# A change to a kernel

A Trainium2 kernel in raw Bass. Each change is traced through the code before it is run; then its result is given, and at the end why.

## The inputs

From the reference program:

~~~python
D_MODEL = 2048
BATCH = 1
SEQ = 256
DEPTH = 1
MIX_WIDTH = D_MODEL
DIFF_WIDTH = MIX_WIDTH // 2
MLA_WIDTH = MIX_WIDTH - DIFF_WIDTH
DIFF_HEAD_DIM = 64
DIFF_V_DIM = 2 * DIFF_HEAD_DIM
DIFF_HEADS = DIFF_WIDTH // DIFF_V_DIM
DIFF_ROT_DIM = DIFF_HEAD_DIM // 4
ROPE_THETA = 500000.0
LAMBDA_INIT_STD = 0.1
MLA_V_DIM = 128
MLA_HEADS = MLA_WIDTH // MLA_V_DIM
MLA_NOPE_DIM = 128
MLA_ROPE_DIM = 64
MLA_ROPE_THETA = 10000.0
Q_LORA_RANK = D_MODEL // 4
KV_LORA_RANK = D_MODEL // 8
D_FF = 4 * D_MODEL
Q_BLOCK = 128
NORM_EPS = 1e-6
N_MOD = 6
DIFF_Q_COLS = DIFF_HEADS * 2 * DIFF_HEAD_DIM
DIFF_K_COLS = DIFF_HEADS * 2 * DIFF_HEAD_DIM
DIFF_V_COLS = DIFF_HEADS * DIFF_V_DIM
IN_COLS = DIFF_Q_COLS + DIFF_K_COLS + DIFF_V_COLS + Q_LORA_RANK + KV_LORA_RANK + MLA_ROPE_DIM
FOX_HEADS = 8
FOX_HEAD_DIM = 128
FOX_WIDTH = FOX_HEADS * FOX_HEAD_DIM
NSA_HEADS = 8
NSA_KV_GROUPS = 2
NSA_HPG = NSA_HEADS // NSA_KV_GROUPS
NSA_QK_DIM = 192
NSA_V_DIM = 128
CMP_BLOCK = 32
def setup_inputs(seed=0):
    out = dict(first_inputs(seed))
    for name, value in second_inputs(seed + 1).items():
        if name != "x":
            out[name + "_2"] = value
    return out
def setup_inputs(seed=0):
    import zlib
    import numpy as np
    out = dict(_drawn_inputs(seed))
    spreads = {}
    factors = {'g_norm_mix': 8.0,
     'lambda_q1': 200.0,
     'lambda_k1': 64.0,
     'lambda_q2': 8.0,
     'lambda_k2': 8.0,
     'g_diff_sub': 6.597,
     'g_q_a': 8.0,
     'g_kv_a': 8.0,
     'g_norm_ffn': 3.283,
     'norm_attn_2': 5.527,
     'fox_f_bias_2': 64.0,
     'fox_q_gain_2': 8.0,
     'fox_k_gain_2': 8.0,
     'nsa_q_gain_2': 8.0,
     'nsa_kc_gain_2': 8.0,
     'nsa_ks_gain_2': 8.0,
     'nsa_kw_gain_2': 8.0,
     'cmp_pe_k_2': 8.0,
     'cmp_pe_v_2': 42.794,
     'norm_ffn_2': 4.033}
    for name, (base, spread) in spreads.items():
        noise = np.random.default_rng([zlib.crc32(name.encode()), seed]).standard_normal(out[name].shape)
        drawn = base * np.exp(spread * noise) if base else spread * noise
        out[name] = __import__('jax').numpy.asarray(drawn.astype(out[name].dtype))
    for name, factor in factors.items():
        out[name] = (out[name] * factor).astype(out[name].dtype)
    return out
~~~

## The kernel

This version passes the check below. Parts that the changes do not touch are left out, as marked.

~~~python
from contextlib import ExitStack
import numpy as np
import concourse.bass as bass
from concourse import mybir
F32 = mybir.dt.float32
F32R = mybir.dt.float32r
I32 = mybir.dt.int32
U8 = mybir.dt.uint8
ACT = mybir.ActivationFunctionType
ALU = mybir.AluOpType
AX = mybir.AxisListType.X
P = 128
D = 2048
KD = D // P
T = 256
NT = T // P
CW = 512
# ... lines 18 to 20 left out
HEADS = 8
# ... lines 22 to 64 left out
class At:
    def __init__(self, k, m=0, i=0):
        self.k, self.m, self.i = k, m, i
    def __add__(self, d):
        return At(self.k + d, self.m, self.i)
    def times(self, f, base=0):
        return At(self.k * f + base, self.m * f, self.i)
    def slot(self, ring):
        assert self.m % ring == 0
        return self.k % ring
    def round(self, ring):
        return At(self.k // ring, self.m // ring, self.i)
    def val(self, d=0):
        return self.i * self.m + (self.k + d) if self.m else self.k + d
    def known(self):
        return self.m == 0
class Counts:
    def __init__(self):
        self.load = self.half = self.acc = 0
# ... lines 84 to 90 left out
def chunk_loop(eng, total, uniform, body, enter=None, leave=None):
# ... lines 92 to 104 left out
def build(nc, A, out):
    ctx = ExitStack()
    with ctx:
        sems = {}
        def S(name):
            if name not in sems:
                sems[name] = ctx.enter_context(nc.semaphore(name))
            return sems[name]
# ... lines 113 to 131 left out
        mxs = sb("mxs", [P, 64])
# ... lines 133 to 147 left out
        h_hi = place("h_hi", [P, KD, T], F32R, 88)
        h_lo = place("h_lo", [P, KD, T], F32R, 104)
# ... lines 150 to 180 left out
        pm = [place(f"pm{b}", [P, NT, T], F32, 16 + 2 * b) for b in range(2)]
# ... lines 182 to 249 left out
        acc = [ctx.enter_context(nc.psum_tensor(f"acc{b}", [P, NT, CW], F32)) for b in range(2)]
# ... lines 251 to 275 left out
        first_half, first_load, first_mac, at, half = [], {}, {}, 0, 0
# ... lines 277 to 307 left out
        acc_free = [S(f"acc_free{b}") for b in range(2)]
# ... lines 309 to 323 left out
        def load_chunk(ring, w, row0, col, width, nk, h, L, between=None):
            for q in range(-(-nk // 4)):
                k = min(4, nk - 4 * q)
                src = w[row0 + CW * q:row0 + CW * q + P * k, bass.ds(col, width)].rearrange("(k p) n -> p k n", p=P)
                ring(L, raw[:, L.slot(RING), 0:k, 0:width], src, lo_done, h + min(2 * q + 2, -(-nk // 2)))
                L = L + 1
                if between and between(q, L):
                    L = L + 1
        def split_hi(act, h, L, j, dst, src):
            if j == 0:
                act.wait_ge(raw_loaded[L.slot(RING)], L.round(RING).times(16).val(16))
            if not h.known() or h.k >= RING:
                act.wait_ge(half_used, h.val(1 - RING))
            nc.scalar.activation(dst, src, ACT.Copy).then_inc(hi_done, 1)
        def split_lo(dve, h, dst, src, hi):
            dve.wait_ge(hi_done, h.val(1))
            nc.vector.tensor_tensor(dst, src, hi.bitcast(F32), ALU.subtract).then_inc(lo_done, 1)
        def half_places(h, L, j, k, width):
            return (w_hi[:, h.slot(RING), 0:k, 0:width], w_lo[:, h.slot(RING), 0:k, 0:width],
                    raw[:, L.slot(RING), 2 * j:2 * j + k, 0:width])
        def mac_after(nk, macs, at_end=False):
            nl = -(-nk // 4)
# ... lines 346 to 364 stand in the diff
                    after(j)
        def pe_half(pe, h, b, j, nk, width, st_hi, st_lo):
            pe.wait_ge(lo_done, h.val(1))
            slot = h.slot(RING)
            for kt in range(2 * j, min(2 * j + 2, nk)):
                for n, (st, w) in enumerate(((st_hi, w_hi), (st_hi, w_lo), (st_lo, w_hi))):
                    for t in range(NT):
                        last = nc.tensor.matmul(acc[b][:, t, 0:width], st[:, kt, t * P:(t + 1) * P],
# ... lines 373 to 383 stand in the diff
                if after:
                    after(j)
        def pe_transposes(pe, use, blocks):
            b, r = use.slot(2), use.round(2)
            if not r.known() or r.k:
# ... lines 389 to 395 left out
        def tp_wait(eng, use):
            eng.wait_ge(tp_full[use.slot(2)], use.round(2).val(1))
# ... lines 398 to 400 left out
        def _(sp):
# ... lines 402 to 404 left out
            macs_so_far = 0
# ... lines 406 to 409 left out
            def ada_loads(count):
                nonlocal macs_so_far
                for _ in range(count):
                    ada(At(macs_so_far), At(n.load))
                    n.load += 1
                    macs_so_far += 1
            def weights(w, chunks, nk, row0=0, col0=0, uniform=None, widths={}, macs=0, macs_at_end=False):
                nonlocal macs_so_far
                nh, nl = -(-nk // 2), -(-nk // 4) + macs
                def chunk(c):
                    where = mac_after(nk, macs, macs_at_end and c.known() and c.k == 0)
                    def between(q, L):
                        if q in where:
                            ada(c.times(macs, macs_so_far) + where.index(q), L)
                            return True
                    load_chunk(ring, w, row0, c.times(CW, col0).val(), widths.get(c.k, CW) if c.known() else CW, nk,
                               c.times(nh, n.half), c.times(nl, n.load), between)
                chunk_loop(sp, chunks, chunks if uniform is None else uniform, chunk,
                           lambda i: ring.enter(i, {lo_done.name: 2 * nh, mac_done.name: 2 * macs}), ring.leave)
                n.half += nh * chunks
                n.load += nl * chunks
                macs_so_far += macs * chunks
# ... lines 432 to 440 left out
            for nth in range(len(FIRST)):
                if nth == 1:
                    gate_bias(GATE_M, 1)
                name, col, width, nk = first_part(nth)
                for q in range(-(-nk // 4)):
                    L, k = At(n.load + first_load[nth, q]), min(4, nk - 4 * q)
                    src = A[name][0][CW * q:CW * q + P * k, col:col + width].rearrange("(k p) n -> p k n", p=P)
                    ring(L, raw[:, L.slot(RING), 0:k, 0:width], src, lo_done,
                         At(n.half + first_half[nth] + min(2 * q + 2, nk // 2)))
                    if (nth, q) in first_mac:
                        ada(At(macs_so_far), At(n.load + first_mac[nth, q]))
                        macs_so_far += 1
            n.load += FIRST_LOADS
            n.half += FIRST_HALVES
            weights(A["w_out"][0], 4, KD, macs=4)
# ... lines 456 to 465 left out
            def compress_load(q):
                L, done = At(n.load + 2 * q + 1), At(n.half + 4 * q + 4)
# ... lines 468 to 550 left out
        def _(act):
# ... lines 552 to 595 left out
            def scaled(tag, chunks):
                for c in chunks:
# ... lines 598 to 637 left out
            def first_chunk(prepare, piece, rest=None):
                def after(j):
# ... lines 640 to 645 left out
                    elif j > 3:
                        piece(j - 2)
                        if j == KD // 2 - 1:
                            piece(j - 1)
# ... lines 650 to 656 stand in the diff
                        if c.known() and c.k == 0:
                            if first:
                                first(j)
                        elif j == min(1, nh - 1):
                            drain(c + -1)
                        elif j == 3 and late:
                            late(c + -1)
                        if c.known() and c.k in during:
# ... lines 665 to 671 stand in the diff
                    if late:
                        late(At(chunks - 1))
                n.half += nh * chunks
                n.load += nl * chunks
                n.acc += chunks
            def copy_out(dst, nk, widths={}, rstd=None):
                nh, half0, acc0 = -(-nk // 2), n.half, n.acc
                def drain(c):
                    w = widths.get(c.k, CW) if c.known() else CW
                    act.wait_ge(half_used, c.times(nh, half0).val(nh))
                    a = c + acc0
                    nc.scalar.activation(dst[:, 0, bass.ds(c.times(CW).val(), w)], acc[a.slot(2)][:, 0, 0:w],
                                         ACT.Copy, scale=1.0 if rstd is None else rstd).then_inc(acc_free[a.slot(2)], 1)
                return drain
            def gained_hi(tag, first_use, gain0):
                def piece(p):
                    bank, _ = tp_wait(act, At(first_use + p))
                    for kk in range(2):
                        k = 2 * p + kk
                        last = nc.scalar.activation(h_hi[:, k, :], bank[:, kk * T:(kk + 1) * T], ACT.Copy,
# ... lines 692 to 698 left out
            n.load = 2 * KD
# ... lines 700 to 715 left out
            def drained(nth):
                name, col, width, nk = first_part(nth)
                dst = {"w_in": proj, "w_q_b": q_tok, "w_kv_b": kv_tok}[name]
                act.wait_ge(half_used, n.half + first_half[nth] + nk // 2)
                for t in range(NT):
                    nc.scalar.activation(dst[:, t, col:col + width], acc[nth % 2][:, t, 0:width], ACT.Copy).then_inc(
                        acc_free[nth % 2], 1)
# ... lines 723 to 726 left out
            def latent_squares(lo, width, col, nth):
                act.wait_ge(acc_free[nth % 2], 2 * (nth // 2) + 2)
                for t in range(NT):
                    last = nc.scalar.activation(unread_l[:, 0:width], proj[:, t, lo:lo + width], ACT.Square,
# ... lines 731 to 771 left out
            def first_step(g):
# ... lines 773 to 782 left out
                elif g == 13:
                    act.wait_ge(S("lambda_dots"), 1)
                    nc.scalar.activation(lamb[:, 2:4], lamb[:, 0:2], ACT.Exp).then_inc(S("lambda_exp"), 1)
# ... lines 786 to 817 left out
            for nth in range(len(FIRST)):
                name, col, width, nk = first_part(nth)
                for j in range(nk // 2):
                    g = first_half[nth] + j
                    h, L = At(n.half + g), At(n.load + first_load[nth, j // 2])
                    hi, lo, src = half_places(h, L, j % 2, 2, width)
                    split_hi(act, h, L, j % 2, hi, src)
# ... lines 825 to 828 left out
            nc.scalar.activation(krT[64:P, :], bank[64:P, 0:T], ACT.Copy).then_inc(free, 1)
            head_squares(7)
            head_std(1)
            n.half += FIRST_HALVES
# ... lines 833 to 840 stand in the diff
                        nc.scalar.activation(dst[:, 2 * pair:2 * pair + 2, :].rearrange("p a b -> p (a b)"), bank[:], ACT.Copy,
                                             scale=MLA_SCALE).then_inc(free, 1)
                bank, free = tp_wait(act, At(use + u))
# ... lines 844 to 849 stand in the diff
                                     ACT.Copy).then_inc(free, 1)
            use += 17
            o1_piece = split_piece(oT, h_hi, "o1")
            def gate_rows(gate, q):
                bank, free = tp_wait(act, At(use + q))
                nc.scalar.activation(gate[:, q * CW:(q + 1) * CW], bank[:], ACT.Copy).then_inc(free, 1)
            for i in range(HEADS + 1):
                if i < HEADS:
# ... lines 858 to 864 stand in the diff
                    for q in (2 * i, 2 * i + 1):
# ... lines 866 to 871 stand in the diff
                    if h >= 2:
                        act.wait_ge(S("mla_pv"), h - 1)
# ... lines 874 to 879 stand in the diff
                    act.wait_ge(S("mla_o"), HEADS)
                if 1 <= j < 5:
                    o1_piece(j + 3)
            def squares_of_x1(c):
# ... lines 884 to 890 stand in the diff
                if not (c.known() and c.k == 0):
                    tp_wait(act, c.times(2, ff_use - 1))
                a = c + ff_acc
                nc.scalar.activation(relu[:], acc[a.slot(2)][:], ACT.Relu).then_inc(acc_free[a.slot(2)], 2)
# ... lines 895 to 900 left out
            for part in range(2):
                ff_use, ff_half, ff_acc = use + 8 * (part == 0), n.half, n.acc
                weights(8, KD, relu_drain, late=f_hi_out, macs=0 if part else 2, leave_last=True, macs_at_end=part == 0,
# ... lines 904 to 934 left out
                weights(4, HALF1 // P, lambda c: None, first=during_ff2, uniform=0,
                        during={c + 1: during_next(c) for c in range(3)} if part else {})
# ... lines 937 to 959 left out
            def square_part(j):
                if 2 <= j < 6:
                    if j == 2:
                        a = fox_acc + 3
                        act.wait_ge(acc_free[a % 2], 2 * (a // 2) + 2)
# ... lines 965 to 979 left out
            weights(6, KD, fox_drain, uniform=4, during={4: square_part, 5: during_v}, first=first_fox, leave_last=True)
# ... lines 981 to 1010 left out
            def heads_squared(j):
                if 2 <= j < 7:
                    if j == 2:
                        a = nsa_acc + 4
                        act.wait_ge(acc_free[a % 2], 2 * (a // 2) + 2)
# ... lines 1016 to 1050 left out
            weights(7, KD, nsa_out, uniform=0, widths=w6, leave_last=True,
                    first=lambda j: fox_out(At(5)) if j == 1 else None,
                    during={0: during_logits, **{c: during_nsa(c) for c in range(1, 7)}})
# ... lines 1054 to 1073 left out
            def gate_drain(kind, c, dst):
                half_gone(merge_first[kind, c] + 7)
                b = (n.acc + merge_nth[kind, c]) % 2
                for t in range(NT):
                    nc.scalar.activation(dst[:, t, :], acc[b][:, t, :], ACT.Sigmoid,
                                         scale=stat[:, 14 + t:15 + t]).then_inc(acc_free[b], 1)
# ... lines 1080 to 1086 left out
            def compress_step(g):
# ... lines 1088 to 1144 left out
                elif g == 30:
                    act.wait_ge(S("cmp_shifted"), 1)
                    nc.scalar.activation(pc[:, :, :, 0:NB], pc[:, :, :, 0:NB], ACT.Exp).then_inc(S("cmp_exp"), 1)
# ... lines 1148 to 1207 left out
            weights(4, KD, lambda c: None, uniform=0, leave_last=True,
                    late=squares_of_x4, first=last_merged,
                    during={c + 1: pieces_of(c) for c in range(3)})
# ... lines 1211 to 1220 left out
            done = 0
            for g, size in enumerate(GRP2):
                def gate_and_up(j, first):
# ... lines 1224 to 1231 left out
                    def after_up(jj):
                        if jj == 1:
# ... lines 1234 to 1236 left out
                            act.wait_ge(acc_free[a.slot(2)], a.round(2).times(2).val())
# ... lines 1238 to 1243 left out
                def hidden_out(j):
                    for b in range(2):
                        bank, _ = tp_wait(act, j.times(2, use + 2 * done + b))
# ... lines 1247 to 1259 left out
        def _(dve):
# ... lines 1261 to 1297 left out
            macs_so_far = 0
            def mac(m, L):
                position, k = m.k // KD, At(m.k % KD, m.m, m.i)
                a = acc_ada[position]
                dve.wait_ge(raw_loaded[L.slot(RING)], L.round(RING).times(16).val(16))
                w = raw[:, L.slot(RING)].rearrange("p a b -> p (a b)")
                c_k = cT[:, bass.ds(k.val(), 1)]
                if k.known() and k.k == 0 and position in (GATE_M, GATE_F):
                    dve.wait_ge(S("gate_bias"), 16 if position == GATE_M else 32)
                if k.known() and k.k == 0 and position not in (GATE_M, GATE_F):
                    V.tensor_scalar(a[:], w, c_k, None, ALU.mult).then_inc(S("mac_done"), 1)
                else:
                    dve.wait_ge(S("mac_done"), m.val())
                    V.scalar_tensor_tensor(a[:], w, c_k, a[:], ALU.mult, ALU.add).then_inc(S("mac_done"), 1)
# ... lines 1312 to 1316 left out
            def macs(count):
# ... lines 1318 to 1333 left out
            macs(1)
            mod_column(0, 2)
            macs(2 * KD - macs_so_far)
# ... lines 1337 to 1376 left out
            def split_sbuf(src, hi, lo, done):
                link(V.tensor_copy(hi, src))
                V.tensor_tensor(lo, src, hi.bitcast(F32), ALU.subtract).then_inc(done, 1)
            def modulated(tag, first_use):
                def piece(p):
                    u = At(first_use + p)
                    dve.wait_ge(tp_free[u.slot(2)], u.round(2).val(1))
                    split_sbuf(ttmp[p % 2][:], h_hi[:, 2 * p:2 * p + 2, :], h_lo[:, 2 * p:2 * p + 2, :],
# ... lines 1385 to 1392 left out
            def first_chunk(prepare, piece, rest=None):
                def after(j):
# ... lines 1395 to 1400 left out
                    elif j > 3:
                        piece(j - 2)
                        if j == KD // 2 - 1:
                            piece(j - 1)
# ... lines 1405 to 1411 stand in the diff
                    def after(j):
                        if c.known() and c.k == 0:
                            if first:
                                first(j)
                        elif j == min(1, nh - 1):
                            drain(c + -1)
                        elif j == 3 and late:
                            late(c + -1)
                        if c.known() and c.k in during:
                            during[c.k](j)
# ... lines 1422 to 1428 stand in the diff
                    if late:
                        late(At(chunks - 1))
                n.half += nh * chunks
                n.load += nl * chunks
                n.acc += chunks
                macs_so_far += macs * chunks
            def copy_out(dst, nk, widths={}, rstd=None):
                nh, half0, acc0 = -(-nk // 2), n.half, n.acc
                def drain(c):
                    w = widths.get(c.k, CW) if c.known() else CW
# ... lines 1439 to 1441 left out
                    if rstd is None:
                        V.tensor_copy(to, bank).then_inc(acc_free[a.slot(2)], 1)
                    else:
                        V.tensor_scalar(to, bank, rstd, None, ALU.mult).then_inc(acc_free[a.slot(2)], 1)
                return drain
            def gained_lo(tag, first_use, gain0):
                def piece(p):
                    dve.wait_ge(S(tag + "_hi"), p + 1)
                    u = At(first_use + p)
                    for kk in range(2):
                        k = 2 * p + kk
                        last = V.scalar_tensor_tensor(h_lo[:, k, :], tp[u.slot(2)][:, kk * T:(kk + 1) * T],
                                                      vecB[:, gain0 + k:gain0 + k + 1], h_hi[:, k, :].bitcast(F32),
# ... lines 1455 to 1457 left out
            def all_drained(name):
                for b in range(2):
                    dve.wait_ge(acc_free[b], 2 * ((n.acc + 1 - b) // 2))
# ... lines 1461 to 1472 left out
            def rope_part(nth):
                col = first_part(nth)[1]
                dve.wait_ge(acc_free[nth % 2], 2 * (nth // 2) + 2)
# ... lines 1476 to 1491 left out
            def latent_variance(k, width):
                dve.wait_ge(S("lat_squares"), k + 1)
                V.tensor_scalar(stat[:, 2 * k:2 * k + 2], sums[:, 32 + 2 * k:34 + 2 * k], 1.0 / width, EPS,
                                ALU.mult, ALU.add).then_inc(S("lat_var"), 1)
            def latent_scaled(k, lo, width):
                dve.wait_ge(S("lat_std"), k + 1)
                link(V.reciprocal(stat[:, 8 + 2 * k:10 + 2 * k], stat[:, 4 + 2 * k:6 + 2 * k]))
                for t in range(NT):
                    last = V.tensor_scalar(proj[:, t, lo:lo + width], proj[:, t, lo:lo + width],
# ... lines 1501 to 1522 left out
            def head_step(g):
# ... lines 1524 to 1543 left out
                if h is not None:
# ... lines 1545 to 1550 left out
                    dve.wait_ge(free, at.round(2).val(1))
# ... lines 1552 to 1592 left out
            for nth in range(len(FIRST)):
                name, col, width, nk = first_part(nth)
                for j in range(nk // 2):
                    g = first_half[nth] + j
                    h, L = At(n.half + g), At(n.load + first_load[nth, j // 2])
                    hi, lo, src = half_places(h, L, j % 2, 2, width)
                    split_lo(dve, h, lo, src, hi)
                    first_step(g)
                    if (j % 2 == 1 or nk == 2) and (nth, j // 2) in first_mac:
                        mac(At(macs_so_far), At(n.load + first_mac[nth, j // 2]))
                        macs_so_far += 1
            first_use = use
            for nth in (8, 9, 10):
                dve.wait_ge(acc_free[nth % 2], 2 * (nth // 2) + 2)
# ... lines 1607 to 1612 left out
            n.load += FIRST_LOADS
            n.acc += len(FIRST)
            for k in (3, 5, 7, 9, 13, 15):
                bank, free = tp_wait(dve, At(use + k))
                dst, pair, scale = ((qnT, k - 3, MLA_SCALE), (qrT, k - 7, MLA_SCALE), (knT, k - 13, 1.0))[(k > 6) + (k > 10)]
# ... lines 1618 to 1623 stand in the diff
                    h = i - 1
                    dve.wait_ge(S("mla_exp"), i)
                    k = 32 + 2 * h
                    link(V.reciprocal(rcp[:, k:k + 2], sums[:, k:k + 2]))
                    for t in range(NT):
# ... lines 1629 to 1644 stand in the diff
                    dve.wait_ge(tp_free[b], uses_before(upto, b))
            def add_gated(nk, ready, gate):
                nh, half0, acc0 = nk // 2, n.half, n.acc
                def drain(c):
                    if c.known() and c.k == 0:
# ... lines 1650 to 1653 left out
                    for t in range(NT):
                        V.tensor_tensor(gtmp[t][:], acc[a.slot(2)][:, t, :], gate[:, cols], ALU.mult).then_inc(
                            acc_free[a.slot(2)], 1)
                    dve.wait_ge(acc_free[a.slot(2)], a.round(2).times(2).val(2))
                    for t in range(NT):
                        last = V.tensor_tensor(x[:, t, cols], x[:, t, cols], gtmp[t][:], ALU.add)
                    last.then_inc(ready, 1)
                return drain
            def split(j):
# ... lines 1663 to 1669 stand in the diff
            def last_x1():
                x1_drain(At(3))
                mod_column(4, scale_use)
            def square_drain(c):
                a = c + ff_acc
                dve.wait_ge(acc_free[a.slot(2)], a.round(2).times(2).val(2))
# ... lines 1676 to 1683 left out
            for part in range(2):
# ... lines 1685 to 1687 left out
                weights(8, KD, square_drain, late=f_lo_out, macs=0 if part else 2, leave_last=True, first=during_ff1,
                        macs_at_end=part == 0)
# ... lines 1690 to 1713 left out
                weights(4, HALF1 // P, x_drain, first=during_ff2, leave_last=True, uniform=0,
                        during={c + 1: during_next(c) for c in range(3)} if part else {})
# ... lines 1716 to 1779 left out
            weights(6, KD, fox_out, uniform=4, during={1: finish_x3, 4: head_sums, 5: during_v}, first=first_fox,
                    leave_last=True)
            use += 24
            logits_acc = n.acc
            def log_gates(g):
                if g == 2:
                    dve.wait_ge(acc_free[logits_acc % 2], 2 * (logits_acc // 2) + 2)
# ... lines 1787 to 1898 left out
            weights(7, KD, nsa_out, uniform=0, widths=w6, leave_last=True,
                    first=lambda j: fox_out(At(5)) if j == 1 else None,
                    during={0: during_logits, **{c: during_nsa(c) for c in range(1, 7)}})
# ... lines 1902 to 1952 left out
            def fox_merged(c):
                gate, up = [n.acc + merge_nth[kind, c] for kind in ("gate_a", "up_a")]
                dve.wait_ge(acc_free[gate % 2], 2 * (gate // 2) + 2)
                dve.wait_ge(half_used, n.half + merge_half(merge_first["up_a", c] + 3) + 1)
                V.tensor_tensor(mg_a[c], acc[up % 2][:], mg_a[c], ALU.mult).then_inc(acc_free[up % 2], 2)
            merge_half0, merge_acc0 = n.half, n.acc
            def merged(c):
                gate, up = [merge_acc0 + merge_nth[kind, c] for kind in ("gate_b", "up_b")]
                up_a = merge_acc0 + merge_nth["up_a", c]
                dve.wait_ge(acc_free[gate % 2], 2 * (gate // 2) + 2)
                dve.wait_ge(acc_free[up_a % 2], 2 * (up_a // 2) + 2)
                dve.wait_ge(half_used, merge_half0 + merge_half(merge_first["up_b", c] + 3) + 1)
                V.tensor_tensor(sg_b[c], acc[up % 2][:], sg_b[c], ALU.mult).then_inc(acc_free[up % 2], 2)
                dve.wait_ge(acc_free[up % 2], 2 * (up // 2) + 2)
# ... lines 1967 to 2098 left out
            def add_to_x(nk, ready):
                nh, half0, acc0 = nk // 2, n.half, n.acc
                def drain(c):
# ... lines 2102 to 2106 left out
                    if ready is not None:
                        dve.wait_ge(acc_free[a.slot(2)], a.round(2).times(2).val(2))
# ... lines 2109 to 2114 left out
            weights(4, KD, x4_drain, first=last_merged, uniform=0, leave_last=True,
                    during={c + 1: pieces_of(c) for c in range(3)})
# ... lines 2117 to 2132 left out
            done = 0
            for g, size in enumerate(GRP2):
                up_half, up_acc = n.half, n.acc
                def up_drain(j):
                    a = j.times(2, up_acc) + 1
                    gate = a + -1
                    dve.wait_ge(acc_free[gate.slot(2)], gate.round(2).times(2).val(2))
                    dve.wait_ge(half_used, j.times(16, up_half).val(16))
                    for t in range(NT):
                        V.scalar_tensor_tensor(hs2[:, t, :], acc[a.slot(2)][:, t, :], stat[:, 6 + t:7 + t], hs2[:, t, :],
                                               ALU.mult, ALU.mult).then_inc(acc_free[a.slot(2)], 1)
                def hidden_out(j):
                    for b in range(2):
                        dve.wait_ge(S("f2_hi_done"), j.times(2).val(2 * done + b + 1))
# ... lines 2147 to 2149 left out
                def gate_and_up(j, first):
# ... lines 2151 to 2161 left out
                    def during_up(k):
                        if k == 1:
                            dve.wait_ge(S("silu_sigmoid"), j.val(done + 1))
                            if not (first and g == 0):
                                tp_wait(dve, j.times(2, use + 2 * done - 1))
                            for t in range(NT):
                                V.scalar_tensor_tensor(hs2[:, t, :], acc[a.slot(2)][:, t, :], stat[:, 6 + t:7 + t],
                                                       sg2[:, t, :], ALU.mult, ALU.mult).then_inc(acc_free[a.slot(2)], 1)
# ... lines 2170 to 2184 left out
                weights(4, 4 * size, x_drain, uniform=0, first=last_hidden, leave_last=not last_group)
                done += size
        @block.tensor
        def _(pe):
# ... lines 2189 to 2196 left out
            def ada_sum(g, use):
                a, u = acc_ada[g], At(use)
                b = u.slot(2)
                pe.wait_ge(tp_free[b], u.round(2).val())
# ... lines 2201 to 2214 left out
            def modulated(tag, first_use):
# ... lines 2216 to 2219 left out
                def before(j):
# ... lines 2221 to 2229 left out
                return before, after
            def modulated_ahead(tag, first_use):
# ... lines 2232 to 2235 left out
                def before(j):
# ... lines 2237 to 2243 left out
                return before, after
            def prepared(tag):
                return (lambda j: pe.wait_ge(S(tag + "_ready"), j + 1)), None
# ... lines 2247 to 2250 left out
            def turned_x(ready, first_use):
                def before(j):
                    u = At(first_use + j)
                    pe.wait_ge(tp_free[u.slot(2)], u.round(2).val(1))
                def after(j):
# ... lines 2256 to 2262 stand in the diff
                    def after(j):
                        if is_first:
                            if first[1]:
                                first[1](j)
                        elif j == 1 and late:
                            late(c + -1)
                        if c.known() and c.k in during:
# ... lines 2270 to 2276 stand in the diff
            mix_before, mix_after = modulated("mix", 3)
            use = 11
            def turn_heads(u, col, part):
                pe.wait_ge(S("diff_roped"), part)
                TR(pe, At(use + u), grid(proj, col))
            def head_step(g):
# ... lines 2283 to 2287 left out
                if h is not None:
                    if h == 4:
                        pe.wait_ge(acc_free[0], 8)
                    at, u = At(use + VALUE_USE[h]), At(use + TURN_USE[h])
                    pe.wait_ge(tp_free[u.slot(2)], u.round(2).val(1))
                    pe.wait_ge(tp_free[at.slot(2)], at.round(2).val())
# ... lines 2294 to 2300 left out
                if h is not None:
# ... lines 2302 to 2304 left out
                    if h % 4 == 0:
                        for v in (u, At(u.k - 1)):
                            pe.wait_ge(tp_free[v.slot(2)], v.round(2).val(1))
# ... lines 2308 to 2330 left out
            for nth in range(len(FIRST)):
                name, col, width, nk = first_part(nth)
                st_hi, st_lo = {"w_in": (h_hi, h_lo), "w_q_b": (c_hi, c_lo), "w_kv_b": (c_hi[:, 4:6, :], c_lo[:, 4:6, :])}[name]
                if nth >= 2:
                    pe.wait_ge(acc_free[nth % 2], 2 * (nth // 2))
                for j in range(nk // 2):
# ... lines 2337 to 2339 left out
                    elif g in (64, 65, 70):
                        u = At(use + {64: 17, 65: 18, 70: 24}[g])
                        pe.wait_ge(tp_free[u.slot(2)], u.round(2).val(1))
                    pe_half(pe, At(n.half + g), nth % 2, j, nk, width, st_hi, st_lo)
# ... lines 2344 to 2357 left out
            for nth in (8, 9, 10):
                pe.wait_ge(acc_free[nth % 2], 2 * (nth // 2) + 2)
# ... lines 2360 to 2367 left out
            for nth in (13, 14):
                pe.wait_ge(acc_free[nth % 2], 2 * (nth // 2) + 2)
# ... lines 2370 to 2374 left out
            def gate_sum(position, use, q):
                u = At(use + q)
                pe.wait_ge(tp_free[u.slot(2)], u.round(2).val())
                if q == 0:
# ... lines 2379 to 2390 stand in the diff
                if i < 2:
                    for q in (2 * i, 2 * i + 1):
# ... lines 2393 to 2398 stand in the diff
                    TR(pe, At(use + h), grid(pm[h % 2], 0))
                if i >= 2:
                    h = i - 2
                    u = At(use + h)
                    pe.wait_ge(tp_free[u.slot(2)], u.round(2).val(1))
                    if h >= 2:
                        pe.wait_ge(S("mla_o"), h - 1)
                    for kk in range(2):
# ... lines 2407 to 2414 stand in the diff
            def turn_relu(c):
                r = c + ffc
                pe.wait_ge(S("relu_squared"), r.val(1))
                for b in range(2):
# ... lines 2419 to 2422 left out
            for part in range(2):
                ff_use = use + 8 if part == 0 else use
                weights(8, KD, h_hi, h_lo, late=turn_relu, first=modulated_ahead("ff", use) if part == 0 else (None, None))
                use = ff_use + 16
                all_split = use
                def before(j):
# ... lines 2429 to 2440 left out
                weights(4, HALF1 // P, f_hi, f_lo, uniform=0, first=(before, during_ff2),
                        during={c + 1: turn_gained(c) for c in range(3)} if part else {})
# ... lines 2443 to 2454 left out
            weights(6, KD, h_hi, h_lo, uniform=4, first=turned_x("x_gained", use), during={5: turn_early})
# ... lines 2456 to 2470 left out
            def fox_part(g):
# ... lines 2472 to 2494 left out
                if u is not None:
                    at = At(probs_use + u)
                    pe.wait_ge(tp_free[at.slot(2)], at.round(2).val(1))
# ... lines 2498 to 2518 left out
            weights(7, KD, h_hi, h_lo, uniform=0, widths={6: HEADS + NSA_W - 6 * CW},
                    during={0: turn_late, **{c: during_nsa(c) for c in range(1, 7)}})
# ... lines 2521 to 2551 left out
            def turn_sums(s, u):
                u = At(use + u)
                pe.wait_ge(tp_free[u.slot(2)], u.round(2).val())
# ... lines 2555 to 2559 left out
            def copied(u):
                u = At(use + u)
                pe.wait_ge(tp_free[u.slot(2)], u.round(2).val(1))
# ... lines 2563 to 2633 left out
            def unit_step(g):
# ... lines 2635 to 2648 left out
                if u is not None:
                    at = At(unit_use + u)
                    pe.wait_ge(tp_free[at.slot(2)], at.round(2).val(1))
# ... lines 2652 to 2661 left out
            for kind, c in MERGE:
                a, g0 = n.acc + merge_nth[kind, c], merge_first[kind, c]
                pe.wait_ge(acc_free[a % 2], 2 * (a // 2))
# ... lines 2665 to 2668 left out
                st_hi, st_lo = {"up_a": (oa_hi, oa_lo), "up_b": (ob_hi, ob_lo)}.get(kind, (h_hi, h_lo))
# ... lines 2670 to 2677 left out
            def merged_split():
                def before(j):
# ... lines 2680 to 2685 left out
            def when_split(upto, halves, turn_last):
                def before(j):
# ... lines 2688 to 2696 left out
            weights(4, KD, m_hi, m_lo, uniform=0, first=merged_split(),
                    during={c + 1: turn_x4(c) for c in range(3)})
# ... lines 2699 to 2701 left out
            done = 0
            for g, size in enumerate(GRP2):
                up_acc = n.acc
                def turn_hidden(j):
                    a = j.times(2, up_acc) + 1
                    pe.wait_ge(acc_free[a.slot(2)], a.round(2).times(2).val(2))
                    for b in range(2):
                        TR(pe, j.times(2, use + 2 * done + b), grid(hs2, 2 * b * P))
                def gate_and_up(j, first):
                    h, a = j.times(16, n.half), j.times(2, n.acc)
                    if first:
                        before, after = norm_first if g == 0 else (None, None)
                    else:
                        before, after = None, lambda k: turn_hidden(j + -1) if k == 3 else None
# ... lines 2716 to 2742 left out
~~~

## The check

Each version is built for the chip and then run in the instruction-level simulator with its race detector on. The run must end, and the outputs must be finite and agree with the reference within bounds. A version can fail by a data race, a semaphore race, a deadlock, NaN or inf, wrong values, a read of memory that it has not written, or a refusal by the build. The simulator fills memory that was never written with NaN and refuses most reads of bytes that still belong to an earlier tile.

## Change 1, to the kernel above

~~~diff
--- before.py
+++ after.py
@@ -346,19 +346,21 @@
             return (nl - 2, nl - 1) if at_end else {0: (), 1: (0,), 2: (0, nl // 2), 4: (0, 1, 2, 3)}[macs]
         def load_of(j, where):
             return j // 2 + sum(1 for q in where if q < j // 2)
-        def act_halves(act, nk, width, h, L, after=None, where=()):
+        def act_halves(act, nk, width, h, L, after=None, where=(), done=0):
             for j in range(-(-nk // 2)):
                 Lj = L + load_of(j, where)
                 hi, lo, src = half_places(h + j, Lj, j % 2, min(2, nk - 2 * j), width)
-                split_hi(act, h + j, Lj, j % 2, hi, src)
+                if j >= done:
+                    split_hi(act, h + j, Lj, j % 2, hi, src)
                 if after:
                     after(j)
-        def dve_halves(dve, nk, width, h, L, after=None, where=(), mac=None):
+        def dve_halves(dve, nk, width, h, L, after=None, where=(), mac=None, done=0):
             nh = -(-nk // 2)
             for j in range(nh):
                 Lj = L + load_of(j, where)
                 hi, lo, src = half_places(h + j, Lj, j % 2, min(2, nk - 2 * j), width)
-                split_lo(dve, h + j, lo, src, hi)
+                if j >= done:
+                    split_lo(dve, h + j, lo, src, hi)
                 if (j % 2 == 1 or j == nh - 1) and j // 2 in where:
                     mac(where.index(j // 2), Lj + 1)
                 if after:
@@ -373,11 +375,11 @@
                                                 w[:, slot, kt - 2 * j, 0:width],
                                                 start=(kt == 0 and n == 0), stop=(kt == nk - 1 and n == 2))
             last.then_inc(half_used, 1)
-        def pe_halves(pe, nk, width, h, a, st_hi, st_lo, before=None, after=None):
+        def pe_halves(pe, nk, width, h, a, st_hi, st_lo, before=None, after=None, done=0):
             b, used = a.slot(2), a.round(2).times(2)
             if not used.known() or used.k:
                 pe.wait_ge(acc_free[b], used.val())
-            for j in range(-(-nk // 2)):
+            for j in range(done, -(-nk // 2)):
                 if before:
                     before(j)
                 pe_half(pe, h + j, b, j, nk, width, st_hi, st_lo)
@@ -650,7 +652,7 @@
                             piece(j)
                 return after
             def weights(chunks, nk, drain, uniform=None, widths={}, first=None, late=None, macs=0, leave_last=False,
-                        during={}, macs_at_end=False):
+                        during={}, macs_at_end=False, done=0):
                 nh, nl = -(-nk // 2), -(-nk // 4) + macs
                 def chunk(c):
                     def after(j):
@@ -665,7 +667,8 @@
                             during[c.k](j)
                     act_halves(act, nk, widths.get(c.k, CW) if c.known() else CW, c.times(nh, n.half),
                                c.times(nl, n.load), after,
-                               mac_after(nk, macs, macs_at_end and c.known() and c.k == 0))
+                               mac_after(nk, macs, macs_at_end and c.known() and c.k == 0),
+                               done if c.known() and c.k == 0 else 0)
                 chunk_loop(act, chunks, chunks if uniform is None else uniform, chunk)
                 if not leave_last:
                     drain(At(chunks - 1))
@@ -833,8 +836,14 @@
             n.load += FIRST_LOADS
             n.acc += len(FIRST)
             use += 28
+            out_where = mac_after(KD, 4)
+            def out_split(j):
+                h, L = At(n.half + j), At(n.load + load_of(j, out_where))
+                hi, lo, src = half_places(h, L, j % 2, 2, CW)
+                split_hi(act, h, L, j % 2, hi, src)
             for u in (1, 2, 11, 12):
                 if u == 11:
+                    out_split(0)
                     for k in (4, 6, 8, 10):
                         bank, free = tp_wait(act, At(use + k))
                         dst, pair = ((qnT, (k - 3) % 4), (qrT, (k - 7) % 4))[k > 6]
@@ -844,6 +853,7 @@
                 k = 2 * (u - 1 if u < 3 else u - 9)
                 nc.scalar.activation(oT[:, k:k + 2, :].rearrange("p a b -> p (a b)"), bank[:], ACT.Copy,
                                      scale=lamb[:, 6:7]).then_inc(free, 1)
+            out_split(1)
             for k in (14, 16):
                 bank, free = tp_wait(act, At(use + k))
                 nc.scalar.activation(knT[:, 2 * (k - 13):2 * (k - 13) + 2, :].rearrange("p a b -> p (a b)"), bank[:],
@@ -858,7 +868,7 @@
                     act.wait_ge(S("mla_max"), i + 1)
                     for t in range(NT):
                         k = 2 * i + t
-                        last = nc.scalar.activation(pm[i % 2][:, t, :], acc[i % 2][:, 0, t * T:(t + 1) * T], ACT.Exp,
+                        last = nc.scalar.activation(pm[i % 2][:, t, :], acc[(i + 1) % 2][:, 0, t * T:(t + 1) * T], ACT.Exp,
                                                     bias=mxs[:, 32 + k:33 + k], accum_out=sums[:, 32 + k:33 + k])
                     last.then_inc(S("mla_exp"), 1)
                 if i < 2:
@@ -866,6 +876,8 @@
                         gate_rows(gate_m, q)
                     if i == 1:
                         use += 4
+                if i == HEADS:
+                    out_split(2)
                 if i >= 1:
                     h = i - 1
                     bank, free = tp_wait(act, At(use + h))
@@ -874,6 +886,8 @@
                     nc.scalar.activation(pmT[h % 2][:].rearrange("p a b -> p (a b)"), bank[:], ACT.Copy).then_inc(free, 1)
                     if h < 4:
                         o1_piece(h)
+                if i == HEADS:
+                    out_split(3)
             use += HEADS
             def split(j):
                 if j == 1:
@@ -884,7 +898,7 @@
                 act.wait_ge(S("x1_ready"), c.k + 1)
                 chunk_squares("ff", c.k)
             weights(4, KD, lambda c: None, late=squares_of_x1, uniform=0, macs=4,
-                    first=split, leave_last=True)
+                    first=split, leave_last=True, done=4)
             use += 1
             def relu_drain(c):
                 act.wait_ge(half_used, c.times(8, ff_half).val(8))
@@ -1405,7 +1419,7 @@
                             piece(j)
                 return after
             def weights(chunks, nk, drain, uniform=None, widths={}, first=None, late=None, macs=0, leave_last=False,
-                        during={}, macs_at_end=False):
+                        during={}, macs_at_end=False, done=0):
                 nonlocal macs_so_far
                 nh, nl = -(-nk // 2), -(-nk // 4) + macs
                 def chunk(c):
@@ -1422,7 +1436,8 @@
                     dve_halves(dve, nk, widths.get(c.k, CW) if c.known() else CW, c.times(nh, n.half),
                                c.times(nl, n.load), after,
                                mac_after(nk, macs, macs_at_end and c.known() and c.k == 0),
-                               lambda o, L: mac(c.times(macs, macs_so_far) + o, L))
+                               lambda o, L: mac(c.times(macs, macs_so_far) + o, L),
+                               done if c.known() and c.k == 0 else 0)
                 chunk_loop(dve, chunks, chunks if uniform is None else uniform, chunk)
                 if not leave_last:
                     drain(At(chunks - 1))
@@ -1618,6 +1633,13 @@
                 V.tensor_scalar(dst[:, 2 * pair:2 * pair + 2, :].rearrange("p a b -> p (a b)"), bank[:], scale, None,
                                 ALU.mult).then_inc(free, 1)
             use += 17
+            out_where = mac_after(KD, 4)
+            def out_split(j):
+                h, L = At(n.half + j), At(n.load + load_of(j, out_where))
+                hi, lo, src = half_places(h, L, j % 2, 2, CW)
+                split_lo(dve, h, lo, src, hi)
+            for j in range(2):
+                out_split(j)
             o1_piece = split_piece(oT, h_hi, h_lo, "o1")
             for i in range(HEADS + 2):
                 if 1 <= i <= HEADS:
@@ -1629,16 +1651,20 @@
                         last = V.tensor_scalar(pm[h % 2][:, t, :], pm[h % 2][:, t, :], rcp[:, k + t:k + t + 1], None,
                                                ALU.mult)
                     last.then_inc(S("mla_probs"), 1)
+                    if i == HEADS:
+                        out_split(2)
                     if i >= 3 and i < 7:
                         o1_piece(i - 3)
                 if i < HEADS:
                     dve.wait_ge(S("mla_scores"), i + 1)
-                    V.tensor_reduce(mxs[:, 32 + 2 * i:34 + 2 * i], acc[i % 2][:, 0, :].rearrange("p (t k) -> p t k", t=NT),
+                    V.tensor_reduce(mxs[:, 32 + 2 * i:34 + 2 * i], acc[(i + 1) % 2][:, 0, :].rearrange("p (t k) -> p t k", t=NT),
                                     AX, ALU.max, negate=True).then_inc(S("mla_max"), 1)
                 if i >= 2:
                     h = i - 2
                     dve.wait_ge(S("mla_pv"), h + 1)
                     V.tensor_copy(oT[:, HEADS + h, :], sc[h % 2][:, 0:T]).then_inc(S("mla_o"), 1)
+                    if i == HEADS:
+                        out_split(3)
             use += 4 + HEADS
             def gate_there(upto):
                 for b in range(2):
@@ -1663,7 +1689,7 @@
                 if 1 <= j < 5:
                     o1_piece(j + 3)
             x1_drain = add_gated(KD, S("x1_ready"), gate_m)
-            weights(4, KD, x1_drain, macs=4, first=split, leave_last=True)
+            weights(4, KD, x1_drain, macs=4, first=split, leave_last=True, done=4)
             scale_use = use
             use += 1
             ffc = 0
@@ -2256,7 +2282,7 @@
                     if j in (3, 4):
                         turn_x(ready, first_use, j + 3)
                 return before, after
-            def weights(chunks, nk, st_hi, st_lo, uniform=None, widths={}, first=(None, None), late=None, during={}):
+            def weights(chunks, nk, st_hi, st_lo, uniform=None, widths={}, first=(None, None), late=None, during={}, done=0):
                 nh = -(-nk // 2)
                 def chunk(c):
                     is_first = c.known() and c.k == 0
@@ -2270,7 +2296,7 @@
                             during[c.k](j)
                     before = first[0] if is_first else None
                     pe_halves(pe, nk, widths.get(c.k, CW) if c.known() else CW, c.times(nh, n.half), c + n.acc,
-                              st_hi, st_lo, before, after)
+                              st_hi, st_lo, before, after, done if is_first else 0)
                 chunk_loop(pe, chunks, chunks if uniform is None else uniform, chunk)
                 n.half += nh * chunks
                 n.acc += chunks
@@ -2379,12 +2405,18 @@
                     pe.wait_ge(S("mac_done"), (position + 1) * KD)
                 MM(tp[u.slot(2)][:], ones[:], acc_ada[position][:, q * CW:(q + 1) * CW], start=True, stop=True).then_inc(
                     tp_full[u.slot(2)], 1)
+            def out_half(j):
+                a = At(n.acc)
+                if j == 0:
+                    pe.wait_ge(acc_free[a.slot(2)], a.round(2).times(2).k)
+                pe.wait_ge(S("o1_ready"), j + 1)
+                pe_half(pe, At(n.half + j), a.slot(2), j, KD, CW, h_hi, h_lo)
             for i in range(HEADS + 2):
                 if i < HEADS:
                     if i >= 2:
                         pe.wait_ge(S("mla_exp"), i - 1)
                     for t in range(NT):
-                        dst = acc[i % 2][:, 0, t * T:(t + 1) * T]
+                        dst = acc[(i + 1) % 2][:, 0, t * T:(t + 1) * T]
                         MM(dst, qnT[:, i, t * P:(t + 1) * P], knT[:, i, :], start=True, stop=False)
                         last = MM(dst, qrT[:, i, t * P:(t + 1) * P], krT[:], start=False, stop=True)
                     last.then_inc(S("mla_scores"), 1)
@@ -2393,6 +2425,9 @@
                         gate_sum(GATE_M, use, q)
                     if i == 1:
                         use += 4
+                if i == HEADS:
+                    pe.wait_ge(S("mla_exp"), HEADS - 1)
+                    out_half(0)
                 if 1 <= i <= HEADS:
                     h = i - 1
                     pe.wait_ge(S("mla_probs"), i)
@@ -2407,8 +2442,10 @@
                         last = MM(sc[h % 2][:, 0:T], kv_tok[:, kk, h * T + P:(h + 1) * T], pmT[h % 2][:, kk, :],
                                   start=kk == 0, stop=kk == 1)
                     last.then_inc(S("mla_pv"), 1)
+                if i == HEADS:
+                    out_half(1)
             use += HEADS
-            weights(4, KD, h_hi, h_lo, first=prepared("o1"))
+            weights(4, KD, h_hi, h_lo, first=prepared("o1"), done=2)
             ada_sum(4, use)
             use += 1
             ffc = 0
~~~

### Trace

1. Hunks in order.
- `act_halves`, `dve_halves`: new `done`; `split_hi`/`split_lo` are skipped for j < done, while `after` and `mac` still run.
- `pe_halves`: starts at j = done.
- ACT `weights`: passes `done` for chunk 0 only.
- ACT: `out_split(0)` before k = 4, 6, 8, 10; `out_split(1)` before k = 14, 16; `out_split(2)` and `(3)` in trip i = 8. These touch `raw`, `w_hi`, `hi_done`.
- ACT exp reads `acc[(i + 1) % 2]`; the w_out `weights` gets done=4.
- DVE: `weights` passes `done`; `out_split(0)` and `(1)` before the loop, `(2)` and `(3)` in trip 8; the max reads `acc[(i + 1) % 2]`; w_out done=4.
- PE: `weights` with `done`; `out_half(0)` and `(1)` in trip 8; scores go to `acc[(i + 1) % 2]`; w_out done=2.

2. Numbers. `IN_COLS` = 1024·3 + 512 + 256 + 64 = 3904, so 8 chunks of w_in with nk = 16. w_q_b has 1536 columns, 3 chunks, nk = 4. w_kv_b has 2048 columns, 4 chunks, nk = 2. `len(FIRST)` = 15 and the halves are 64 + 6 + 4 = 74. The code's nth 8, 9, 10 and g = 64, 65, 70 agree. After FIRST, n.acc = 15 and n.half = 74. On PE the updates of n are in lines left out, but nothing printed between `gate_sum` and the w_out `weights` changes n, so `out_half` sees the values that `weights` starts from. The same holds on DVE, where `add_gated` captures n.half.

3. Which bank does `out_half` fill? a = 15, slot 1, so `acc[1][:, 0]` and `acc[1][:, 1]`, each 512 fp32 = one 2 KiB bank. Its wait is `acc_free[1]` >= 7·2 = 14. Uses nth 1, 3, ..., 13 give 7·2 = 14, so it is met. Scores: i = 0 to `acc[1]`, i = 1 to `acc[0]`, i = 6 to `acc[1]`, i = 7 to `acc[0]`. The last score user of `acc[1]` is i = 6. `pe.wait_ge(S("mla_exp"), HEADS - 1)` waits for 7, the exp of i = 6. ACT ran that after `mla_max` >= 7, so the DVE read of `acc[1]` is finished too. No collision on bank 1.

4. Is the start of the loop safe with the swap? Scores i = 0 now overwrite the bank of nth 13, i = 1 that of nth 14. PE waited `for nth in (13, 14)`: `acc_free[1]` >= 14 and `acc_free[0]` >= 16. Both are drained. From i = 2, `mla_exp` >= i - 1 covers score i - 2 in the same bank. All three users (matmul, `tensor_reduce`, Exp) were changed to (i + 1) % 2, so no reader is left on the old bank.

5. Does anything write `acc[1]` between half 0 and chunk 0's end? In trip 8 `i < HEADS` is false, so there are no scores. The transposes go to `tp`, PV to `sc`. The four acc banks, with `tp` and `sc` apart, are distinct banks. The Trainium skill's PSUM page says that `first_mm` clears bits of its own bank × quadrants only; the starts in `tp` and `sc` leave the open group in `acc[1]` alone. `start` is at kt == 0, n == 0, once for each t, and each t has its own bank. Halves 0 and 1 cover kt 0..3; `weights` resumes at j = 2 with kt = 4, start false, into c + n.acc = 15, slot 1. The sum is complete with none twice.

6. Chunk 1 goes to a = 16, slot 0, with `acc_free[0]` >= 16, already met by FIRST. Its previous occupant is score 7, read by DVE max and ACT exp. PE passes `mla_probs` >= 8 in trip 8, and DVE signalled that after `mla_exp` >= 8. Ordered.

7. Indices of the early splits. `mac_after(KD, 4)` = (0, 1, 2, 3), the tuple `weights` uses with macs=4 and at_end false. `load_of` gives 0, 0, 2, 2 for j = 0..3. SP loads q0, ada, q1, ada, ..., nl = 8, so q0 at L+0 and q1 at L+2. The addresses are right. `split_hi` waits for `raw_loaded` when j % 2 == 0, which is j = 0 and 2. `hi_done` and `lo_done` count 75..78 in order on both engines, and the next split is j = 4, value 79.

8. Does postponing the mac at L+1 block SP? `RING` is left out. `slot` asserts m % ring == 0 with m as small as 4 in looped chunks, so 2 or 4 are plausible. With 4, L+2 and L+3 reuse slots L-2, L-1 of FIRST, which DVE finished in its FIRST loop. With 2, L+2 reuses L+0, freed by `lo_done` of halves 0 and 1, done before the loop; L+1 reuses L-1; L+3 waits for the mac at L+1. DVE runs that mac at j = 1 of `weights`, and first needs L+4 at j = 4, after macs 0 and 1 at j = 1 and 3. No cycle in either case. The mac order and `mac_done` values are unchanged.

9. `w_hi` reuse. `split_hi` waits `half_used` >= h + 1 - RING. With 4: 71, 72, 73, 74, all FIRST halves. With 2: 73, 74, 75, 76. ACT's `out_split(0)` follows the copies of u = 1 and 2, whose transposes appear to be issued in lines 2344 to 2357, after PE's FIRST loop, so 73 and 74 come without ACT. 75 is `out_half(0)`, 76 is `out_half(1)`, tested next. `w_lo` is protected through `hi_done`.

10. Cycle test of trip 8, with the strict value 2. PE `out_half(0)` needs `mla_exp` 7 (ACT trip 6), `o1_ready` 1 (DVE trip 3) and `lo_done` 75 (DVE before the loop). None waits for trip 8. ACT `out_split(2)` follows. DVE needs `mla_exp` 8 (ACT trip 7), signals `mla_probs` 8, then waits `hi_done` 77, which ACT gives. PE then transposes head 7, and does PV for head 6 after ACT's trip 7 copy and `mla_o` 5. `out_half(1)` needs `lo_done` 76 and `o1_ready` 2, both early. ACT copies head 7 with `mla_pv` 6, then `out_split(3)` meets 76. DVE takes `mla_pv` 7, then `hi_done` 78. PE trip 9 needs `tp_free` from ACT's copy, which precedes `out_split(3)`, and `mla_o` 6 from DVE trip 7. Closed without a cycle.

11. Before the loop: DVE waits `hi_done` 76 after k = 15. ACT issues `out_split(1)` before k = 14 and 16, and it waits for nothing that DVE does afterwards. DVE's k = 13 and 15 copies are ahead of its own wait. No cycle.

12. Operand content for `out_half`: `h_hi`/`h_lo` columns 0..3 are pieces 0 and 1, covered by `o1_ready` >= j + 1, the same index as `prepared("o1")`. Pieces 4..7 still run in `split(j)`, since `after` is called for skipped j. For j = 0..3 ACT makes pieces 4, 5, 6, then splits half 4, needing `half_used` 75 or 77. 77 is PE j = 2, needing `o1_ready` 3 and `lo_done` 77, both available.

13. Is each chunk-0 test on the skipped path? ACT tests `c.known() and c.k == 0`, the same test that runs `first`; PE uses `is_first`, which also carries the `prepared` wait. The positional arguments match the new signatures (after where, after mac, after after). The operands of the added instructions have the same shapes and engines as the ordinary splits and halves. No new buffer is allocated.

14. Whether another buffer overlaps `w_hi` or `w_lo` during the MLA loop is in lines left out. The printed `pm` at 16 to 20 KiB and `h_hi`/`h_lo` from 88 KiB do not show an overlap.

15. Weighing. No printed line gives a fault. The riskiest new access is the PE write of `acc[1]` by `out_half(0)` while the last heads are still in progress; `pe.wait_ge(S("mla_exp"), HEADS - 1)` together with the bank swap closes it. What remains is the unprinted placement of the weight rings. The forecast is a pass.

Verdict before the run: it passes the check (chance of passing: 88 in 100).

### Result

The version passed the check. It also gave the right result on a Trainium2 chip.

## Why change 1 passed

A near version deadlocked:

~~~text
DeadlockException: Deadlock detected!
simulate(): machine quiescent with 40 timeline(s) still parked — deadlock:
  core 0 I-1382: parked on SemWait { wait: SyncWait { sync_type: semaphore, id: 128, ant_name: Some("cmp_in"), wait_mode: sem_ge_imm, wait_value: Some(1), wait_reg: None }, receive_overhead_ns: 35 }
  core 0 I-1963: parked on SemWait { wait: SyncWait { sync_type: semaphore, id: 158, ant_name: Some("mla_o"), wait_mode: sem_ge_imm, wait_value: Some(8), wait_reg: None }, receive_overhead_ns: 8 }
[cut]
~~~

From that version to this one:

~~~diff
--- before.py
+++ after.py
@@ -887,4 +887,6 @@
                     if h < 4:
                         o1_piece(h)
+                if i == HEADS:
+                    out_split(3)
             use += HEADS
             def split(j):
@@ -897,5 +899,5 @@
                 chunk_squares("ff", c.k)
             weights(4, KD, lambda c: None, late=squares_of_x1, uniform=0, macs=4,
-                    first=split, leave_last=True, done=3)
+                    first=split, leave_last=True, done=4)
             use += 1
             def relu_drain(c):
~~~

The riskiest place is DVE trip 8, where `out_split(3)` waits for `hi_done` 78 before trip 9 can raise `mla_o` to 8. ACT's `if i == HEADS: out_split(3)` keeps it right: ACT gives 78 after its head 7 copy, and its `half_used` wait asks at most 76 (if `RING` is 2), which PE's `out_half(1)` supplies in trip 8.

The near version lacked that call and used `done=3` on ACT. Half 3 then came in `weights` at j = 3, after `after(1)` had run `split(1)` with `act.wait_ge(S("mla_o"), HEADS)`. DVE, at `mla_o` 7, stood before `hi_done` 78; ACT stood before `mla_o` 8. The message prints I-1963 parked on `mla_o` with wait value 8, which fits ACT's line. The DVE side is likely, since the list is cut; the `cmp_in` wait is probably held up behind the cycle.

The other risk is the group opened early in `acc[1]`. `pe.wait_ge(S("mla_exp"), HEADS - 1)` and the swap to `acc[(i + 1) % 2]` keep that group from starting while a score in that bank is still to be read. The deciding rule, that each engine runs its stream in order and a semaphore must be raised by something not behind its waiter, comes from the code and the message.

The trace in hindsight. The forecast was right. Step 10 decided it: ACT's trip 8 `out_split(3)` gives `hi_done` 78 without waiting for DVE trip 9. No step on which the forecast rests is proven false. Step 12 left out ACT's `mla_o` 8 wait inside `split(1)`, the very wait on which the near version stopped; step 10's order covers it, because 78 is raised before that wait. Step 8's "with m as small as 4" is false: `a.slot(2)` on `c + n.acc` asserts an even m for a looped chunk, so the load index, with at least 4 loads a chunk, steps by at least 8. Its values for `RING` stay a guess, since that line is left out, and step 9's "appear to be issued" on left-out PE lines; step 14 leaves the placement of the weight rings open. The pass settles these doubts for the simulator, and the correct chip run adds support for this version.

To carry over. When weight splits are pulled ahead into an earlier loop on two engines, check for each half that the producer raises its count before its own next wait on something that the consumer signals only after that half. Compare the call's place and the `done` value on both engines.
